# A change to a kernel

A Trainium2 kernel in raw Bass. Each change is traced through the code before it is run; then its result is given, and at the end why.

## The inputs

From the reference program:

~~~python
D_MODEL = 1024
BATCH = 1
SEQ = 1024
DEPTH = 2
DEC_BATCH = 1
DEC_SEQ = 32
PAST_LEN = 512
CHUNK = 64
N_EVEN = (DEPTH + 1) // 2
N_ODD = DEPTH // 2
SSM_WIDTH = D_MODEL // 2
SSM_GROUP = 16
SSM_GROUPS = SSM_WIDTH // SSM_GROUP
SSM_STATE = 64
DT_MIN = 1e-3
DT_MAX = 1e-1
HEAD_DIM = 64
N_HEADS = (D_MODEL // 2) // HEAD_DIM
N_KV_HEADS = 2
GQ = N_HEADS // N_KV_HEADS
WINDOW = 128
WINDOW_CHUNKS = WINDOW // CHUNK
ROPE_THETA = 10000.0
EVEN_IN = SSM_WIDTH + (N_HEADS + 2 * N_KV_HEADS) * HEAD_DIM
CONV_WIDTH = 3
N_MEM = 256
X_HEADS = 4
X_HEAD_DIM = D_MODEL // X_HEADS
D_FF = 2816
EPS = 1e-6
NEG = -1e30
kernel_name = 'hybrid_s5_swa_shortconv_stream_step'
F32 = jnp.float32
~~~

The reference program's inputs, by name, type and shape:

~~~text
x_prompt: float32 [1, 1024, 1024]
x_sample: float32 [1, 32, 1024]
mem_prompt: float32 [1, 256, 1024]
cache_win_k: float32 [1, 1, 128, 2, 64]
cache_win_v: float32 [1, 1, 128, 2, 64]
state_ssm_re: float32 [1, 1, 32, 64]
state_ssm_im: float32 [1, 1, 32, 64]
state_conv_mix: float32 [1, 1, 2, 1024]
state_conv_ffn: float32 [2, 1, 2, 2816]
cache_mem_k: float32 [2, 1, 256, 4, 256]
cache_mem_v: float32 [2, 1, 256, 4, 256]
norm_mix: float32 [2, 1024]
norm_xattn: float32 [2, 1024]
norm_ffn: float32 [2, 1024]
norm_final: float32 [1024]
w_in_even: float32 [1, 1024, 1280]
w_out_even: float32 [1, 1024, 1024]
ssm_a_re: float32 [1, 32, 64]
ssm_a_im: float32 [1, 32, 64]
ssm_log_dt: float32 [1, 32, 64]
ssm_b_re: float32 [1, 32, 64, 16]
ssm_b_im: float32 [1, 32, 64, 16]
ssm_c_re: float32 [1, 32, 16, 64]
ssm_c_im: float32 [1, 32, 16, 64]
ssm_d: float32 [1, 32, 16]
w_glu: float32 [1, 512, 512]
attn_sinks: float32 [1, 8]
w_in_odd: float32 [1, 1024, 3072]
conv_mix_w: float32 [1, 3, 1024]
w_out_odd: float32 [1, 1024, 1024]
xattn_wq: float32 [2, 1024, 1024]
xattn_wkv: float32 [2, 1024, 2048]
xattn_wo: float32 [2, 1024, 1024]
ffn_w_up: float32 [2, 1024, 5632]
ffn_conv_w: float32 [2, 3, 2816]
ffn_w_down: float32 [2, 2816, 1024]
~~~

## The kernel

This version passes the check below. Parts that the changes do not touch are left out, as marked.

~~~python
from contextlib import ExitStack
import numpy as np
import concourse.bass as bass
from concourse import mybir
F32, F32R, I32 = mybir.dt.float32, mybir.dt.float32r, mybir.dt.int32
ALU = mybir.AluOpType
ACT = mybir.ActivationFunctionType
AX = mybir.AxisListType
P = 128
D, KT = 1024, 8
SEQ, DEC = 1024, 32
NCH, CW = 3, 352
# ... lines 13 to 17 left out
CK, NCK = 8, SEQ // 8
CC = NCK + 1 + DEC // CK
NEG = -1e30
BLK = 1024
# ... lines 22 to 28 left out
N0, T0 = {}, {}
# ... lines 30 to 55 left out
    def __init__(self, sem, names, before=0, start=0):
        self.sem, self.n = sem, len(names)
        self.k = {x: start + before * len(names) + i + 1 for i, x in enumerate(names)}
    def at(self, name, i=0):
        return self.sem, i * self.n + self.k[name]
# ... lines 61 to 69 left out
def build(nc, a):
    with ExitStack() as ctx:
# ... lines 72 to 81 left out
            def put(name, shape, dt=F32):
                t = place(name, shape, dt, offset=pos[0])
                pos[0] += (4 * int(np.prod(shape[1:])) + 31) // 32 * 32
                assert pos[0] <= limit, (name, pos[0] - limit)
                return t
# ... lines 87 to 94 left out
        WR = place("WR", [P, 2, BLK])
        wh_off = cursor[0]
        WH = place("WH", [P, 2, BLK], F32R)
        WL = place("WL", [P, 2, BLK], F32R)
# ... lines 99 to 112 left out
        put = region(arena, end)
# ... lines 114 to 117 left out
        WX = place("WX", [P, 2, BLK], offset=hh_off)
        WHX = put("WHX", [P, 2, BLK], F32R)
        WLX = [put("WLX0", [P, BLK], F32R), place("WLX1", [P, BLK], F32R, offset=rstd_off + 4 * TW)]
        XR = place("XR", [P, KT, TW], offset=x_end - 4 * KT * TW)
        put = region(16512, xh_off)
# ... lines 123 to 128 left out
        q_off = arena + 4 * 4 * CK * CC
        put = region(q_off, q_off + 4 * 4 * TW)
        T3 = put("T3", [P, 16, 8, 16])
        BBR, BBI = put("BBR", [P, 16, 16]), put("BBI", [P, 16, 16])
        CRD, NCID = put("CRD", [P, 16, 32]), put("NCID", [P, 16, 32])
        BR, BI = put("BR", [P, 16, 16]), put("BI", [P, 16, 16])
        KR = place("KR", [P, 512], offset=q_off + 4 * (16 * P + 2 * 256 + 2 * 512))
        put = region(end - 4128, end)
        CR, CI = put("CR", [P, 16, 16]), put("CI", [P, 16, 16])
        DD = place("DD", [16, 512], offset=end - 4128)
        AS = put("AS", [P, 17, 16])
# ... lines 140 to 147 stand in the diff
        KB = put("KB", [P, 1408])
        VB = put("VB", [P, 11, P])
        SMX = put("SMX", [P, 2, 64])
        MASK = put("MASK", [P, 3, 256])
        ROT = put("ROT", [P, P])
        vtt_off = arena + 4 * (4 * CK * CC + 4 * TW + 2 * 1408 + 2 * 64 + 3 * 256 + P)
        VTT = put("VTT", [P, TW])
        KV2 = place("KV2", [P, 512], offset=vtt_off + 2048)
        put("QS", [P, 4, P])
        put("OS", [P, 512])
        put = region(hh_off, hh_end)
        COS, SIN = put("COS", [P, TW]), put("SIN", [P, TW])
        QR = put("QR", [P, 2, TW])
        UG = place("UG", [P, 32, CC], offset=arena)
        SB = place("SB", [P, 2, 8, 256], offset=wh_off)
        PT = place("PT", [P, 8, 2, P], offset=rstd_off)
        put = region(xh_off, x_end)
        BT = put("BT", [P, 2, 16, P])
        ER, EI = put("ER", [P, 16, NCK + 1]), put("EI", [P, 16, NCK + 1])
        HR, HI = put("HR", [P, 16, CC + 1]), put("HI", [P, 16, CC + 1])
        TM = put("TM", [P, 32, P])
        CM = [place("CM0", [P, 32, P], offset=xh_off), place("CM1", [P, 32, P], offset=xh_off + 4 * 32 * P)]
        TMR = place("TMR", [P, CK, 512], offset=hh_off)
        put = region(hh_off, hh_end)
        S1, S2 = put("S1", [P, 16, NCK + DEC // CK]), put("S2", [P, 16, NCK + DEC // CK])
        GY = place("GY", [P, 4, TW], offset=hh_off)
        put = region(arena + 4 * 4 * CK * CC, end)
        GH, GL = put("GH", [P, 4, TW], F32R), put("GL", [P, 4, TW], F32R)
        put = region(arena, end)
# ... lines 177 to 185 left out
        put = region(arena + 46 * 1024, end)
        C2, RSTD2 = put("C2", [P, TW]), put("RSTD2", [P, TW])
        put = region(arena, end)
# ... lines 189 to 194 left out
        PS = ctx.enter_context(nc.psum_tensor("PS", [P, 8, 512], F32))
# ... lines 196 to 211 left out
        def gcol(e, c):
            return GF[:, e, 2 + c * CW:2 + (c + 1) * CW]
        def tapc(e, c):
            return TAPF[:, e, c * CW:(c + 1) * CW]
# ... lines 216 to 238 left out
        tile_done = sem("tile_done")
# ... lines 240 to 244 left out
        par_vec, par_pe, par_act = (sem("par_" + x) for x in ("vec", "pe", "act"))
        c_ld, b_ld, d_ld = sem("par_c_load"), sem("par_b_load"), sem("par_d_load")
        zero_out, rot_out, cm_out, tm_out = sem("zeros_out"), sem("rotations_out"), sem("cm_out"), sem("tm_out")
# ... lines 248 to 260 left out
        add = {q: sem(f"add_{q}") for q in ADDS}
# ... lines 262 to 271 left out
        ivec = Steps(sem("inp_vec"), names)
# ... lines 273 to 276 left out
        aa_vec = Steps(sem("scores_vec"), ["s0", "s1", "s2", "s3", "max", "maxs", "neg", "ds"])
# ... lines 278 to 281 left out
        ssm_ld, cm_ld = sem("ssm_loads"), sem("ssm_cm_load")
        ssm_v, ssm_copy = sem("ssm_v"), sem("ssm_v_copied")
# ... lines 284 to 295 left out
        for l in (0, 1):
# ... lines 297 to 301 left out
            xv[l] = Steps(sem(f"x{l}_vec"), ["ql0", "ql1s", "ql1a", "ql1b"] + skew([("nm", 0), ("rc", 1), ("pn", 1), ("pl", 3)], 12,
# ... lines 303 to 309 left out
            xp[l] = Steps(sem(f"x{l}_pe"), skew([("S", 0), ("T", 2)], 11, {4: "Vs", 8: "Va"}, "Vb") + ["Vc"])
# ... lines 311 to 323 left out
        for l in (0, 1):
            fv0[l] = Steps(f_sems["first_vec"], ["prompt0", "gate0", "w0", "st0", "a0", "b0", "c0", "sp0", "sm0", "hid0", "prompt1", "gate1", "lo0",
                                                 "w1", "st1", "a1", "b1", "c1", "sp1", "sm1", "hid1", "lo1"], l)
# ... lines 327 to 329 left out
            vec = (["gU2", "gx0p", "gx0", "gU3", "gC22", "gr22", "gC11", "gx1p", "gx1", "gC12", "gr12", "gC21", "gr21"]
                   + [s + str(e) for e in (0, 1) for s in ("w", "st", "a", "b", "c")] + ["sp0", "sm0", "sp1", "sm1", "vU2", "vx0", "vU3", "vC22"])
# ... lines 332 to 343 left out
        for g in range(4):
            if g:
                mixer += [f"{g}C{x}" for x in PRODUCTS] + [f"{g}V{x}" for x in PRODUCTS] + [f"{g}d{o}" for o in range(KT)]
# ... lines 347 to 356 left out
        craw = {"g": Steps(f_raw[0], ["0B", "1V", "2C", "2D", "2B", "3V"]), "v": Steps(f_raw[2], ["1C", "1D", "1B", "2V", "3C", "3D", "3B"])}
# ... lines 358 to 361 left out
            return past(fraw["c"][j + second], 16 * craw[x].k[tag])
        steps = []
        taps = [[f"{x}{e}" for x in ("w", "st", "a", "b", "c")] for e in (0, 1)]
        for g in range(4):
            if g == 0:
                early = [x + "0" for x in ("ccp", "ccs", "cqp", "cqs", "zzp", "zzq", "zzs")] + taps[0] + ["sp0", "sm0"]
                early += [x + "1" for x in ("ccp", "ccs", "cqp", "cqs", "zzp", "zzq", "zzs")] + ["w1", "st1", "a1"]
            else:
                early = ["C" + x for x in ("U2", "x0p", "x0", "U3", "C22", "r22", "C11", "x1p", "x1", "C12", "r12", "C21", "r21")]
# ... lines 371 to 377 stand in the diff
                early += ["Bm22", "BC11", "lo02", "Bx1", "lo11", "lo00", "BC12", "hid0", "lo12", "BC21", "hid1", "lo01", "lo10"]
            steps += [f"{g}{x}" for x in early]
        cv = Steps(sem("c1_vec"), steps)
        steps = []
        for g in range(4):
            if g:
                steps += [f"{g}Cs1", f"{g}Vs1"]
            steps += [f"{g}{x}" for x in (("smp0", "na0", "nb0", "smp1", "na1", "nb1", "Bs1") if g else ("smp0", "na0", "nb0", "Bs1", "smp1", "na1", "nb1"))]
            steps += [f"3hi{x}" for x in ("02", "11", "00", "12", "01", "10")] if g == 3 else [f"{g}hi0", f"{g}hi1"]
        ca = Steps(sem("c1_act"), steps)
        cz = sem("c1_zeroed")
        st_out = {q: sem(f"{q}_state_out") for q in ("f0", "c1", "f1")}
        outs = sem("outputs")
        fin, last_tile = sem("fin_y"), sem("last_tiles")
        mark = {"R": 60, "H": 62, "S": 66, "inp": KT - 1}
        block = ctx.enter_context(nc.Block())
        @block.vector
        def _(dv):
# ... lines 396 to 415 left out
            step = chain(par_vec)
# ... lines 417 to 430 left out
            R = [AS[:, k, :] for k in range(17)]
# ... lines 432 to 480 left out
            def last_adds(ph, first_tile, nxt):
                for m in range(KT + 1):
                    if m < KT:
                        dv.wait_ge(tile_done, first_tile + m)
# ... lines 485 to 543 left out
            def readout_re():
                dv.wait_ge(rot_out, 32)
# ... lines 546 to 552 left out
                mark["C"] = do(dv.tensor_scalar(T2[:], T2[:], -1.0, None, ALU.mult))
# ... lines 554 to 589 left out
                mark["P"] = do(dv.tensor_tensor(PI[:], PI[:], T3[:], ALU.add))
# ... lines 591 to 596 left out
            for j, x in enumerate(INP):
                ps = pset(j % 2)
                if x != "VT":
                    dv.wait_ge(tile_done, T0["inp"] + j + 1)
# ... lines 601 to 605 left out
                if x == "Rq3":
                    dv.wait_ge(tm_out, 16 * CK)
                if x in ("k", "q0", "q1", "q2", "q3"):
                    if x == "q1":
                        dv.wait_ge(*ivec.at("rotS_k"))
                    if x in ("q2", "q3"):
                        dv.wait_ge(*ivec.at({"q2": "rot_q0", "q3": "rot_q1"}[x]))
                    dv.tensor_tensor(tiled(QR[:, QSLOT[x], :]), ps, tiled(RSTD[:]), ALU.mult).then_inc(ivec.sem, 1)
                elif x == "v":
                    dv.tensor_tensor(tiled(VTT[:]), ps, tiled(RSTD[:]), ALU.mult).then_inc(ivec.sem, 1)
                elif x[0] == "u":
# ... lines 617 to 620 left out
                    dv.tensor_tensor(tiled(LNV[:]), ps, tiled(RSTD[:]), ALU.mult).then_inc(ivec.sem, 1)
                elif x[0] == "R":
# ... lines 623 to 625 left out
                    dv.tensor_tensor(tiled(dst), ps, tiled(SIN[:]), ALU.mult).then_inc(ivec.sem, 1)
                    dv.wait_ge(*ivec.at(y))
                    dv.tensor_tensor(qr, qr, COS[:], ALU.mult).then_inc(ivec.sem, 1)
                    dv.wait_ge(*ivec.at("cos_" + y))
                    if y == "k":
                        dv.tensor_tensor(KB[:, P:P + SEQ], LNV[:, 0:SEQ], qr[:, 0:SEQ], ALU.add).then_inc(ivec.sem, 1)
                        dv.tensor_tensor(KB[:, 1280:1312], LNV[:, S0:TW], qr[:, S0:TW], ALU.add).then_inc(ivec.sem, 1)
                    else:
                        dv.tensor_tensor(dst, dst, qr, ALU.add).then_inc(ivec.sem, 1)
                if x == "u0":
                    rotations((1, 2, 4, 8, 16, 32))
                elif x == "u1":
                    mark["E"] = rotations((64,))
                    zero_pads()
                elif x == "u2":
                    input_weights()
                elif x == "u3":
                    powers_re()
                elif x == "Rk":
                    powers_im()
                elif x == "q0":
                    readout_re()
                elif x == "q1":
# ... lines 649 to 655 stand in the diff
                    dv.tensor_tensor(SMX[0:nj, z, 32:40], SMX[0:nj, z, 16:24], SMX[0:nj, z, 24:32], ALU.add).then_inc(ab_vec.sem, 1)
                    dv.wait_ge(*ab_vec.at("sum", j))
                    dv.reciprocal(SMX[0:nj, z, 48:56], SMX[0:nj, z, 32:40]).then_inc(ab_vec.sem, 1)
                if scores:
                    if not (isinstance(k, int) and k < 2):
                        dv.wait_ge(*ab_pe.at("PTd", k - 2))
                    for b in range(4):
                        dv.wait_ge(*aa_pe.at(f"S{b}", k))
                        dv.scalar_tensor_tensor(out=SB[0:nq, s].rearrange("p (a i g) k -> p a i g k", a=2, i=2)[:, b // 2, :, b % 2, :], in0=PS[0:nq, b, :].rearrange("p (h k) -> p h k", h=2),
# ... lines 665 to 672 stand in the diff
                    dv.tensor_scalar(SMX[0:nq, s, 8:16], SMX[0:nq, s, 0:8], -1.0, None, ALU.mult).then_inc(aa_vec.sem, 1)
                    dv.tensor_tensor(SMX[0:nq, s, 40:48], col("sink", 0, 8)[0:nq], SMX[0:nq, s, 0:8], ALU.subtract).then_inc(aa_vec.sem, 1)
                if values:
                    for b, nm in ((2, "PTc"), (3, "PTd")):
                        dv.wait_ge(*ab_pe.at(nm, j))
                        dv.tensor_copy(PT[:, 2 * b:2 * b + 2, :, 0:nj],
# ... lines 679 to 688 stand in the diff
                dv.wait_ge(ssm_rot, 12 + 6 * (t0 // 4))
                for lo, w, init in ((1, NCK, None), (NCK + 2, DEC // CK, ("h0_re", "h0_im"))):
                    for t in range(t0, t0 + 4):
                        for s, h, nm in ((S1, HR, 0), (S2, HI, 1)):
                            dv.tensor_tensor_scan(h[:, t, lo:lo + w], RHO8[:, t:t + 1].to_broadcast([P, w]), s[:, t, 0 if init is None else NCK:][:, 0:w],
                                                  col(init[nm], t) if init else 0.0, ALU.mult, ALU.add).then_inc(ssm_scan, 1)
            for k in range(1, 8):
                att(k, k % 2)
                if 3 <= k < 7:
                    scans(4 * (k - 3))
            att(8, 0, nq=DEC, kind=2)
            att(9, 1, scores=False)
            dv.wait_ge(*ab_act.at("YB", 8))
            dv.wait_ge(ssm_rot, mark["S"])
# ... lines 703 to 706 left out
            def out_add(c, tile):
                m = c % KT
                dv.wait_ge(tile_done, tile)
# ... lines 710 to 713 left out
            for c in range(16):
                out_add(c, T0["outb"] + c + 1)
# ... lines 716 to 725 left out
            for c in range(16, 24):
                out_add(c, T0["outa"] + c - 15)
            last_adds("out", T0["outa"] + 9, "x0")
            def cross(l, prev, nxt):
                q, v, ac, te = f"x{l}", xv[l], xa[l], xp[l]
                t0 = T0[q]
                def take(i, j, bank, tile):
                    if j % NCH == 2:
                        dv.wait_ge(tile_done, tile)
# ... lines 735 to 750 left out
                def attend(i, more=True):
                    tile = i * 10 + (t0 + 3)
                    for k in range(12):
                        t = k
                        if t < 9:
                            nq = query_tile(t)[0]
# ... lines 757 to 759 left out
                            dv.tensor_reduce(NX[0:nq, t % 3, 1:2], PS[0:nq, t % 2, 0:NMEM], AX.X, ALU.max, negate=True).then_inc(v.sem, 1)
                        t = k - 1
                        if 0 <= t < 9:
                            nq = query_tile(t)[0]
                            dv.wait_ge(*ac.at(f"ex{t}", i))
                            dv.reciprocal(NX[0:nq, t % 3, 3:4], NX[0:nq, t % 3, 2:3]).then_inc(v.sem, 1)
                            dv.wait_ge(*v.at(f"rc{t}", i))
                            dv.tensor_scalar(PX[0:nq, t % 3, :], PX[0:nq, t % 3, :], NX[0:nq, t % 3, 3:4], None, ALU.mult).then_inc(v.sem, 1)
                        t = k - 3
                        if 0 <= t < 9:
                            nq, c0, _ = query_tile(t)
                            dv.wait_ge(*(ac if more else xal[l]).at(f"ph{t}", i))
                            dv.tensor_tensor(HL[:, :, c0:c0 + nq], PS[:, 2 + t % 2, 0:NMEM].rearrange("p (d q) -> p d q", d=2)[:, :, 0:nq],
                                             HH[:, :, c0:c0 + nq].bitcast(F32), ALU.subtract).then_inc(v.sem, 1)
# ... lines 774 to 789 left out
                def round_(i):
                    attend(i)
                    for m in range(KT):
                        if m == 2:
                            split(i + 1)
                        dv.wait_ge(tile_done, i * 10 + (t0 + 5 + m))
# ... lines 796 to 798 left out
                dv.wait_ge(tile_done, t0 + 1)
# ... lines 800 to 804 left out
                for x, c in ORDER:
                    dv.wait_ge(*{"s": (xq[l], 1), "a": (xq[l], 2), "b": (tile_done, t0 + 2)}[x])
# ... lines 807 to 814 left out
            def conv_taps(s, e, wname, width, sname, i, filled, between=None, tiles=(GF, TAPF, FWF), f=None, tag=""):
# ... lines 816 to 822 left out
                dv.wait_ge(*s.at(filled, i))
# ... lines 824 to 836 left out
            def ffn(l, nxt):
# ... lines 838 to 842 left out
                def scale(s, e, i, made):
                    dv.wait_ge(*made)
                    dv.tensor_tensor(TAPF[:, e, 0:SEQ], TAPF[:, e, 0:SEQ], RSTD[:, 0:SEQ], ALU.mult).then_inc(s.sem, 1)
                    dv.tensor_tensor(TAPF[:, e, S0:TW], SMP[:, e, :], RSTD[:, S0:TW], ALU.mult).then_inc(s.sem, 1)
# ... lines 847 to 849 left out
                def gate(e, tile):
                    dv.wait_ge(tile_done, tile)
# ... lines 852 to 858 left out
                def hid(e, tile):
                    dv.wait_ge(tile_done, tile)
# ... lines 861 to 879 left out
                def low_piece(e, c, made):
                    dv.wait_ge(*made)
                    dv.tensor_tensor(chunk(HL[:, e, :], c), tapc(e, c), chunk(HH[:, e, :], c).bitcast(F32), ALU.subtract).then_inc(v.sem, 1)
                def group(g, last=False):
                    i = g - 1
                    def op(name, out, in0, in1, how, *needs):
                        for n in needs:
                            dv.wait_ge(*n)
                        dv.tensor_tensor(out, in0, in1, how).then_inc(v.sem, 1)
# ... lines 889 to 906 left out
                    def down_add(m):
                        dv.wait_ge(*te.at(f"d{m}", i))
                        if not first:
                            dv.wait_ge(add[q], g * 8 + (m - 15))
                        dv.tensor_tensor(tiled(X[:, m, :]), tiled(X[:, m, :]), pset(m % 2), ALU.add).then_inc(add[q], 1)
# ... lines 912 to 954 left out
            def final():
                def scale(c, o):
                    if o == 0:
                        dv.wait_ge(n_rs["fin"], 2 * c + 2)
                    x = token_chunk(X[:, o, :], c)
                    dv.scalar_tensor_tensor(out=x, in0=x, scalar=col("g_fin", o), in1=chunk(RSTD, c), op0=ALU.mult, op1=ALU.mult).then_inc(fin, 1)
# ... lines 961 to 973 left out
            def conv(nxt):
# ... lines 975 to 979 left out
                def op(out, in0, in1, how, *needs):
                    for n in needs:
                        dv.wait_ge(*n)
                    dv.tensor_tensor(out, in0, in1, how).then_inc(v.sem, 1)
# ... lines 984 to 988 left out
                def scale(g, e):
                    op(TAPF[:, e, 0:SEQ], TAPF[:, e, 0:SEQ], RSTD[:, 0:SEQ], ALU.mult, ac.at(f"{g}smp{e}"), v.at(f"{g}c{e}"))
                    op(TAPF[:, e, S0:TW], SMP[:, e, :], RSTD[:, S0:TW], ALU.mult)
                def taps(g, e, filled, between=None):
                    conv_taps(v, e, "cm_w", KT, "cm_s", 0, filled, between, tiles=tiles, f=g * 2 + e, tag=str(g))
                def plain(e):
                    dv.wait_ge(tile_done, t0 + 2 * e + 1)
# ... lines 996 to 1000 left out
                    dv.wait_ge(tile_done, t0 + 2 * e + 2)
# ... lines 1002 to 1013 left out
                def first_pair(g):
                    x = f"{g}C"
                    b = banks(x)
                    op(gcol(0, 1), gcol(0, 0), b["b2"], ALU.add, te.at(x + "P6"), ac.at(x + "s1"))
                    op(GF[:, 0, 2 + 2 * CW:2 + SEQ], b["x0"][:, 0:SEQ - 2 * CW], RSTD[:, 2 * CW:SEQ], ALU.mult, te.at(x + "X0"))
                    op(samples(0), b["x0"][:, CW - DEC:CW], RSTD[:, S0:TW], ALU.mult)
                    op(gcol(1, 0), gcol(0, 0), b["b2"], ALU.add, te.at(x + "P7"))
                    op(gcol(1, 1), gcol(1, 0), b["b3"], ALU.subtract, v.at(x + "U3"))
                    op(gcol(1, 1), gcol(1, 1), chunk(RSTD, 1), ALU.mult, v.at(x + "C22"))
                    op(gcol(0, 0), b["b1"], chunk(RSTD, 0), ALU.mult, te.at(x + "P2"))
# ... lines 1024 to 1029 left out
                def down_add(g, m):
                    dv.wait_ge(*te.at(f"{g}d{m}"))
                    if g > 1:
                        dv.wait_ge(add[q], g * 8 + (m - 15))
                    dv.tensor_tensor(tiled(X[:, m, :]), tiled(X[:, m, :]), pset(m % 2), ALU.add).then_inc(add[q], 1)
                def second_pair(g):
                    x = f"{g}V"
                    b = banks(x)
                    op(tapc(0, 1), tapc(0, 0), b["b2"], ALU.add, te.at(x + "P6"), ac.at(x + "s1"))
                    op(GF[:, 0, 2 + 2 * CW:2 + SEQ], b["x0"][:, 0:SEQ - 2 * CW], GF[:, 0, 2 + 2 * CW:2 + SEQ], ALU.mult, te.at(x + "X0"), v.at(f"{g}cqs1"))
                    op(samples(0), b["x0"][:, CW - DEC:CW], samples(0), ALU.mult)
                    op(tapc(1, 0), tapc(0, 0), b["b2"], ALU.add, te.at(x + "P7"))
                    op(tapc(1, 1), tapc(1, 0), b["b3"], ALU.subtract, v.at(x + "U3"))
                    op(gcol(1, 1), tapc(1, 1), gcol(1, 1), ALU.mult, v.at(x + "C22"))
                    op(gcol(0, 0), b["b1"], gcol(0, 0), ALU.mult, te.at(x + "P2"))
                    op(GF[:, 1, 2 + 2 * CW:2 + SEQ], b["x1"][:, 0:SEQ - 2 * CW], GF[:, 1, 2 + 2 * CW:2 + SEQ], ALU.mult, te.at(x + "X1"))
                    op(samples(1), b["x1"][:, CW - DEC:CW], samples(1), ALU.mult)
                    op(tapc(0, 1), tapc(0, 1), b["b3"], ALU.subtract, te.at(x + "P3"))
                    op(gcol(0, 1), tapc(0, 1), gcol(0, 1), ALU.mult, v.at(x + "C12"))
                    def last_piece(k):
                        if k == 0:
                            op(tapc(1, 0), tapc(1, 0), b["b4"], ALU.add, te.at(x + "P4"))
                            op(gcol(1, 0), tapc(1, 0), gcol(1, 0), ALU.mult, v.at(x + "C21"))
                        else:
                            down_add(g, 0)
                    taps(g, 0, f"{g}Vm12", last_piece)
                def low(g, e, made):
                    dv.wait_ge(*made)
                    dv.tensor_tensor(HL[:, e, :], TAPF[:, e, 0:TW], HH[:, e, :].bitcast(F32), ALU.subtract).then_inc(v.sem, 1)
                def low_piece(e, c, made):
                    dv.wait_ge(*made)
                    dv.tensor_tensor(chunk(HL[:, e, :], c), tapc(e, c), chunk(HH[:, e, :], c).bitcast(F32), ALU.subtract).then_inc(v.sem, 1)
# ... lines 1062 to 1083 stand in the diff
                    op(tapc(1, 2), b["x1"], tapc(1, 2), ALU.mult, te.at(x + "X1"))
                    if g == 3:
                        low_piece(1, 1, ac.at("3hi11"))
                        low_piece(0, 0, ac.at("3hi00"))
                    op(gcol(0, 1), gcol(0, 1), b["b3"], ALU.subtract, te.at(x + "P3"))
                    op(tapc(0, 1), gcol(0, 1), tapc(0, 1), ALU.mult, v.at(x + "C12"))
                    if g == 3:
                        low_piece(1, 2, ac.at("3hi12"))
                    op(gcol(1, 0), gcol(1, 0), b["b4"], ALU.add, te.at(x + "P4"))
                    op(tapc(1, 0), gcol(1, 0), tapc(1, 0), ALU.mult, v.at(x + "C21"))
# ... lines 1094 to 1101 left out
                taps(0, 0, "0zzs0")
                scale(0, 0)
# ... lines 1104 to 1113 left out
            ffn(0, "c1")
            conv("x1")
            cross(1, "c1", "f1")
# ... lines 1117 to 1119 left out
        def _(pe):
# ... lines 1121 to 1124 left out
            def tile_a(n, s, pset_i, kt=KT, lhs=None, H=XH, L=XL, wait_lo=True, split=None, rest=None):
# ... lines 1126 to 1136 left out
                mm.then_inc(tile_done, 1)
            def block_b(n, s, marks, H=HH, L=HL, k0=0):
                pe.wait_ge(w_lo, n + 1)
                for o in range(4):
# ... lines 1141 to 1148 left out
                    mm.then_inc(tile_done, 1)
            def norm_total(q, chunks):
                if chunks[0] == 0:
                    pe.wait_ge(n_sum[q], mark.get(q, KT))
# ... lines 1153 to 1159 left out
            def impulses():
                pe.wait_ge(par_vec, mark["P"])
# ... lines 1162 to 1166 left out
            def transposes():
                for ri in range(2):
                    for tq in range(4):
                        b = 6 + tq % 2
                        if 4 * ri + tq >= 2:
                            pe.wait_ge(par_act, 4 * ri + tq - 1)
# ... lines 1173 to 1175 left out
            def quad(part, q, first=False):
                for s in range(4):
# ... lines 1178 to 1196 left out
                    mm.then_inc(tile_done, 1)
# ... lines 1198 to 1205 left out
            for j, x in enumerate(INP):
# ... lines 1207 to 1211 left out
                if x == "VT":
                    pe.wait_ge(*ivec.at("v"))
# ... lines 1214 to 1217 left out
                    mm.then_inc(tile_done, 1)
                elif x[0] == "R":
                    pe.wait_ge(*ivec.at(x[1:]))
# ... lines 1221 to 1224 left out
                    mm.then_inc(tile_done, 1)
# ... lines 1226 to 1230 left out
            def read_out(g):
# ... lines 1232 to 1234 left out
                pe.matmul(o, CM[1][:, g, :], HI[:, t, 0:CC], start=False, stop=True).then_inc(ssm_y, 1)
# ... lines 1236 to 1251 left out
            def att(k, s, nq=P, values=True, scores=True, vb=None, pair=None):
                j, z, nj = k - 1, 1 - s, P if scores else DEC
                if scores:
                    if k:
                        pe.wait_ge(*aa_vec.at("s3", j))
                    else:
                        pe.wait_ge(*ivec.at("rot_q3"))
                        pe.wait_ge(zeroed, mark["Z"])
# ... lines 1260 to 1275 left out
                if not scores:
                    pe.wait_ge(ssm_rot, mark["H"])
# ... lines 1278 to 1308 left out
            def values(k):
# ... lines 1310 to 1312 left out
            pe.wait_ge(par_vec, mark["K"])
            transposes()
            pe.wait_ge(par_act, 8)
            pe.wait_ge(ug_in, 128)
            for x in ("sin_q2", "sin_q3"):
                pe.wait_ge(*ivec.at(x))
            att(0, 0, values=False)
            for t in range(16):
                for ri in range(2):
                    k = 2 * t + ri
                    if k >= 4:
                        pe.wait_ge(ssm_copy_i if ri else ssm_copy, t - 1)
# ... lines 1325 to 1327 left out
                    mm.then_inc(ssm_v, 1)
            pe.wait_ge(ssm_copy, 16)
# ... lines 1330 to 1344 left out
            for b in range(4):
                pe.wait_ge(*glu_vec.at(f"bl{2 * (b // 2) + 1}"))
                block_b(n + b, b % 2, [(add["out"], max(4 * b + o - 1, 1)) if 4 * b + o >= 2 else (ssm_act, 32) for o in range(4)],
                        H=XH if b >= 2 else HH, L=XL if b >= 2 else HL, k0=2 * (b // 2))
# ... lines 1349 to 1361 left out
            for b in range(4):
                pe.wait_ge(*glu_vec.at(f"lo{2 * (b // 2) + 1}"))
                block_b(n + b, b % 2, [(add["out"], 16 + 4 * b + o - 1) if 4 * b + o >= 2 else glu_act.at(f"sig{2 + o}") for o in range(4)],
                        H=XH, L=XL, k0=4 + 2 * (b // 2))
            def down_tile(s, o, ps, ready=None):
# ... lines 1367 to 1373 left out
                mm.then_inc(tile_done, 1)
            def cross(l):
# ... lines 1376 to 1385 left out
                def half_chunk(i, h):
# ... lines 1387 to 1395 left out
                    if h % 2:
                        mm.then_inc(tile_done if j % NCH == 2 else xc[l], 1)
                def attend(i, more=True):
# ... lines 1399 to 1404 left out
                    for k in range(11):
                        t = k
                        if t < 9:
                            nq, c0, st = query_tile(t)
# ... lines 1409 to 1423 left out
                        if 0 <= t < 9:
                            nq = query_tile(t)[0]
# ... lines 1426 to 1450 left out
                def first_output(nb, c):
# ... lines 1452 to 1456 left out
                    if c == 2:
                        mm.then_inc(tile_done, 1)
                def queries(nb):
                    for s in (0, 1):
                        pe.wait_ge(w_lo, nb + (s + 1))
                        pe.wait_ge(add["out" if l == 0 else "c1"], 31 + s)
# ... lines 1463 to 1465 left out
                    for x, c in ORDER:
# ... lines 1467 to 1471 left out
                        mm.then_inc(tile_done if x == "b" else xq[l], 1)
# ... lines 1473 to 1509 left out
            def ffn(l):
# ... lines 1511 to 1536 left out
                def group(g):
                    i = g - 1
                    first = isinstance(g, int) and g == 1
                    def pair(x, banks):
                        for name, op, bank, start, stop in (("P1", "A11", "b1", True, True), ("P5", "S1", "b3", True, True), ("P6", "S2", "b2", True, True),
# ... lines 1542 to 1544 left out
                            if x == "g":
                                if first:
# ... lines 1547 to 1550 left out
                                    if name in ("P5", "P6", "P7", "P4"):
                                        pe.wait_ge(*past(ft_lo[l], {"P5": 4, "P6": 5, "P7": 6, "P4": 8}[name]))
                                elif name in ("P1", "P6", "X0", "X1"):
                                    pe.wait_ge(*v.at({"P1": "vU3", "P6": "vx0", "X0": "vx1", "X1": "vC21"}[name], i - 1))
# ... lines 1555 to 1561 left out
                            if name == "P2":
                                pe.wait_ge(*ac.at(x + "s1", i))
                            if name == "P3":
                                pe.wait_ge(*v.at(x + "C22", i))
# ... lines 1566 to 1594 left out
            def tail_down(nb, q, base, first, second, bank, third, fourth):
# ... lines 1596 to 1614 left out
                piece(0, 1, 0, False).then_inc(tile_done, 1)
                piece(1, 1, 0, False).then_inc(tile_done, 1)
# ... lines 1617 to 1656 left out
            def conv():
# ... lines 1658 to 1683 left out
                def pair(x, free):
                    def at(name):
                        if name in free:
                            pe.wait_ge(*free[name])
                        if x == "0B" and name in ("P5", "P6", "P7", "P4"):
                            pe.wait_ge(*past(ft_lo["c"], {"P5": 4, "P6": 5, "P7": 6, "P4": 8}[name]))
# ... lines 1690 to 1700 left out
                    pe.wait_ge(*ac.at(x + "s1"))
# ... lines 1702 to 1704 left out
                    pe.wait_ge(*v.at(x + "C22"))
# ... lines 1706 to 1738 left out
        def _(sp):
# ... lines 1740 to 1758 left out
            for ri in range(2):
                for q in range(2):
                    sp.dma_start(pair_rows(ri, q, 1 - q), a["zeros"][0:64].rearrange("p (t m) -> p t m", t=16)).then_inc(zero_out, 16)
            for j in range(CK - 1):
                r = 16 * (7 - j)
                sp.dma_start(a["tm"][0:r, j, :], a["zeros"][0:r, 0:512]).then_inc(zero_out, 16)
# ... lines 1765 to 1769 left out
            def ffn_stream(l, skipped):
# ... lines 1771 to 1777 left out
                def group(g, more):
# ... lines 1779 to 1783 left out
                    sp.dma_start(LNV[:, 0:BLK], block(g, 1)).then_inc(raw[2][0], 16)
# ... lines 1785 to 1790 left out
                    sp.dma_start(LNV[:, 0:BLK], block(g, 3)).then_inc(raw[2][0], 16)
# ... lines 1792 to 1800 left out
            def mixer_stream():
                n, r, lo = N0["c1"], N0["c1"] + KV_LATER + PAIRED, flo["c"]
# ... lines 1803 to 1805 left out
                def load(x, half, block):
                    buf = (WR[:, half, :] if x == "g" else LNV[:, 0:BLK] if half == 0 else RA[:])
# ... lines 1808 to 1814 left out
                for g in (1, 2, 3):
                    b = 8 * g - 2
                    x, y = MIXER_SLOTS[f"{g}C"], MIXER_SLOTS[f"{g}V"]
# ... lines 1818 to 1824 left out
                    load(y, 0, b + 3)
                    load(y, 1, b + 6)
                    sp.wait_ge(*lo.at(f"{g}CS4"))
                    load(x, 0, b + 1)
                    load(x, 1, b + 2)
                    sp.wait_ge(*lo.at(f"{g}D1"))
                    load(x, 0, b + 4)
                    sp.wait_ge(*lo.at(f"{g}D3"))
                    load(x, 1, b + 7)
                sp.wait_ge(*lo.at("3VS4"))
# ... lines 1835 to 1856 stand in the diff
            for p in range(3, 8):
                sp.wait_ge(k2_done, p - 2)
                kv_load(p)
            sp.wait_ge(ssm_rot, mark["R"])
            sp.dma_start(CM[1][:].rearrange("p g m -> p (g m)"), a["cm"][:, 1]).then_inc(cm_ld, 16)
            sp.wait_ge(k2_done, 8)
            for m in range(KT):
                sp.dma_start(X[:, m, :], a["x"][:, m, :]).then_inc(x_back, 16)
            stream(N0["outb"] + 2, N0["outb"] + 4)
            sp.wait_ge(ssm_act, 32)
            for j in range(CK):
                sp.dma_start(a["yj"].rearrange("g c j k -> j c g k")[j], UG[16 * j:16 * j + 16, :, :]).then_inc(y_out, 16)
            sp.wait_ge(y_out, 16 * CK)
            sp.dma_start(UJ[:].rearrange("p t j c -> p t (j c)"), a["yj"].rearrange("(t g) c j k -> (g c) t (j k)", g=8)).then_inc(y_in, 16)
            stream(N0["outb"] + 4, N0["f0"] + 4)
# ... lines 1872 to 1881 left out
        def _(pool):
# ... lines 1883 to 1910 left out
            pool.wait_ge(ssm_copy, 16)
            pool.wait_ge(ssm_copy_i, 16)
            for t, lo, w, so in parts:
                hr, hi = HR[:, t, lo:lo + w], HI[:, t, lo:lo + w]
                er, ei = ER[:, t, 1:w + 1], EI[:, t, 1:w + 1]
                s1, s2 = S1[:, t, so:so + w], S2[:, t, so:so + w]
# ... lines 1917 to 1922 left out
            for x, (t, lo, w, so) in enumerate(parts[1:] + parts[:1]):
                pool.wait_ge(ssm_scan, 2 + 16 * min(x + 1, 4))
                hr, hi = HR[:, t, lo:lo + w], HI[:, t, lo:lo + w]
                er, ei = ER[:, t, 1:w + 1], EI[:, t, 1:w + 1]
                s1, s2 = S1[:, t, so:so + w], S2[:, t, so:so + w]
# ... lines 1928 to 1953 left out
            def ffn_blocks(l):
# ... lines 1955 to 2015 left out
                for k0, k1 in ((0, 3), (3, 4)):
                    src = LNV[:].rearrange("p (k c) -> p k c", k=3) if k0 == 0 else RA[:, 0:CW].unsqueeze(1)
                    pool.tensor_tensor(XL[:, k0:k1, CW:2 * CW], src, XH[:, k0:k1, CW:2 * CW].bitcast(F32), ALU.subtract).then_inc(ft_lo[l][0], 1)
# ... lines 2019 to 2024 left out
            def mixer_blocks():
# ... lines 2026 to 2076 left out
                for k0, k1 in ((0, 3), (3, 4)):
                    src = LNV[:].rearrange("p (k c) -> p k c", k=3) if k0 == 0 else RA[:, 0:CW].unsqueeze(1)
                    pool.tensor_tensor(XL[:, k0:k1, CW:2 * CW], src, XH[:, k0:k1, CW:2 * CW].bitcast(F32), ALU.subtract).then_inc(ft_lo["c"][0], 1)
# ... lines 2080 to 2118 left out
        def _(act):
# ... lines 2120 to 2122 left out
            def step(n, s, tiles):
                act.wait_ge(tile_done, tiles)
                hi_block(n + 2, s)
            def norm_tile(q, m, x_final):
                act.wait_ge(*x_final)
                if q == "inp":
                    act.activation(SQN[:, m, :], XR[:, m, :], ACT.Square).then_inc(n_act[q].sem, 1)
                    act.activation(XH[:, m, :], XR[:, m, :], ACT.Copy, scale=col(GAIN[q], m)).then_inc(n_act[q].sem, 1)
# ... lines 2131 to 2135 left out
                if q != "fin":
                    act.activation(XH[:, m, :], X[:, m, :], ACT.Copy, scale=col(GAIN[q], m)).then_inc(n_act[q].sem, 1)
            def rstd(q):
                for c in range(NCH):
                    act.wait_ge(n_tot[q], c + 1)
                    act.activation(chunk(LNV[:], c), PS[:, 6 + c % 2, 0:CW], ACT.Ln, bias=EPSC[:], scale=1.0 / D).then_inc(n_rs[q], 1)
                act.wait_ge(n_rs[q], 3)
                for c in range(NCH):
                    act.activation(chunk(RSTD[:], c), chunk(LNV[:], c), ACT.Exp, scale=-0.5).then_inc(n_rs[q], 1)
# ... lines 2145 to 2151 left out
            def kv_block(part, q, s):
                act.wait_ge(tile_done, q * 4 + (s + 1))
# ... lines 2154 to 2164 left out
            def input_powers():
                act.wait_ge(tile_done, T0["outb"])
                for k in range(8):
                    act.wait_ge(par_pe, k + 1)
                    act.activation(BT[:, k // 4, 4 * (k % 4):4 * (k % 4) + 4, :].rearrange("p t c -> p (t c)"),
                                   PS[:, 6 + k % 2, :], ACT.Copy).then_inc(par_act, 1)
# ... lines 2171 to 2174 left out
            for t, nm in ((CR, "c_re"), (CI, "c_im")):
                act.dma_start(t[:], a[nm]).then_inc(c_ld, 16)
# ... lines 2177 to 2194 left out
            for t, nm in ((BR, "b_re"), (BI, "b_im")):
                act.dma_start(t[:], a[nm]).then_inc(b_ld, 16)
# ... lines 2197 to 2201 left out
            for j, x in enumerate(INP):
# ... lines 2203 to 2208 left out
                if x == "VT":
                    s = j % 2
                    act.wait_ge(tile_done, T0["inp"] + j + 1)
                    act.wait_ge(zeroed, mark["Z"])
                    act.activation(VB[:, 1:9, :].rearrange("p (b s) c -> p b (s c)", b=2), PS[:, 3 * s:3 * s + 2, :], ACT.Copy).then_inc(iact.sem, 1)
                    act.activation(VB[0:DEC, 10, :], PS[0:DEC, 3 * s + 2, 0:P], ACT.Copy).then_inc(iact.sem, 1)
                if x == "u3":
                    act.wait_ge(par_vec, mark["E"])
                    for d, t in ((a["er"], ERP), (a["ei"], EIP)):
                        act.dma_start(d, t[:]).then_inc(rot_out, 16)
# ... lines 2219 to 2222 left out
                if x == "Rq0":
                    act.wait_ge(par_vec, mark["C"])
                    act.dma_start(DD[:], a["d_diag"]).then_inc(d_ld, 16)
                    for ri, t in enumerate((T1, T2)):
                        for h in range(2):
                            act.dma_start(pair_rows(ri, h, h), t[64 * h:64 * h + 64].rearrange("p t j h -> p t (j h)")).then_inc(cm_out, 16)
                if x == "q3":
                    act.wait_ge(par_vec, mark["K"])
                    for i in range(CK):
                        r = 16 * (7 - i)
                        act.dma_start(a["tm"][r:P, i, :], KR[0:P - r, :]).then_inc(tm_out, 16)
                if x[0] == "u":
                    t = int(x[1])
                    act.wait_ge(*ivec.at(x))
                    act.activation(UJ[:, t, :, 0:NCK], LNV[:, 0:SEQ].rearrange("p (c j) -> p j c", j=CK), ACT.Copy).then_inc(iact.sem, 1)
                    act.activation(UJ[:, t, :, NCK + 1:CC], LNV[:, S0:TW].rearrange("p (c j) -> p j c", j=CK), ACT.Copy).then_inc(iact.sem, 1)
# ... lines 2239 to 2241 left out
                if x == "q1":
                    act.wait_ge(*ivec.at("rotS_k"))
# ... lines 2244 to 2260 left out
            def att(k, s, nq=P, values=True, scores=True):
                j, z, nj = k - 1, 1 - s, P if scores else DEC
                if values:
                    for b, nm in enumerate(("PTa", "PTb")):
                        act.wait_ge(*ab_pe.at(nm, j))
                        act.activation(PT[:, 2 * b:2 * b + 2, :, 0:nj], PS[:, 4 + b, :].rearrange("p (h k q) -> p h k q", h=2, k=2)[:, :, :, 0:nj],
                                       ACT.Copy).then_inc(ab_act.sem, 1)
                if scores:
                    act.wait_ge(*aa_vec.at("ds", k))
                    for h in range(8):
                        act.activation(SB[0:nq, s, h, :], SB[0:nq, s, h, :], ACT.Exp, bias=SMX[0:nq, s, 8 + h:9 + h],
                                       accum_out=SMX[0:nq, s, 16 + h:17 + h]).then_inc(aa_act.sem, 1)
                    act.activation(SMX[0:nq, s, 24:32], SMX[0:nq, s, 40:48], ACT.Exp).then_inc(aa_act.sem, 1)
                if values:
                    act.wait_ge(*ab_pe.at("PV", j))
                    act.nop(nofuse=True)
                    act.activation(Q[:, :, S0:TW] if not scores else queries(j), PS[:, 6, 0:4 * nj].rearrange("p (j q) -> p j q", j=4),
                                   ACT.Copy).then_inc(ab_act.sem, 1)
                if scores:
                    if k:
                        kv_evac(k - 1)
                    act.wait_ge(*ab_vec.at("rec", k))
                    for h in range(8):
                        act.activation(SB[0:nq, s, h, :], SB[0:nq, s, h, :], ACT.Copy, scale=SMX[0:nq, s, 48 + h:49 + h]).then_inc(ab_act.sem, 1)
            input_powers()
            for k in range(1, 32, 2):
                act.wait_ge(ssm_v, k + 1)
                act.activation(HI[:, k // 2, 1:CC + 1], PS[:, 4 + k % 4, 0:CC], ACT.Copy).then_inc(ssm_copy_i, 1)
# ... lines 2289 to 2296 left out
            for g in range(32):
                act.wait_ge(ssm_y, 1 + g)
                act.activation(UG[:, g, :], PS[:, g % 8, 0:CC], ACT.Copy).then_inc(ssm_act, 1)
                if g in (11, 19):
                    j = (g - 11) // 8
                    act.wait_ge(*ab_act.at("YB", 8))
                    act.wait_ge(ssm_rot, mark["S"])
# ... lines 2304 to 2324 left out
            for o in range(4):
                act.wait_ge(tile_done, T0["glu"] + o + 1)
# ... lines 2327 to 2333 left out
            def last_norm(ph, n, t, nxt, whole=None):
                for b in range(2):
                    for m in range(4 * b, 4 * b + 4):
                        if whole and m == 6:
                            act.wait_ge(tile_done, whole)
# ... lines 2339 to 2345 left out
            def cross(l, nxt):
# ... lines 2347 to 2365 left out
                def attend(i, more=True):
# ... lines 2367 to 2370 left out
                    for k in range(11):
                        t = k
                        if t < 9:
                            nq = query_tile(t)[0]
                            act.wait_ge(*v.at(f"nm{t}", i))
                            if t >= 3:
                                act.wait_ge(*te.at(f"T{t - 3}", i))
                            act.activation(PX[0:nq, t % 3, :], PS[0:nq, t % 2, 0:NMEM], ACT.Exp, bias=NX[0:nq, t % 3, 1:2], scale=1.0,
                                           accum_out=NX[0:nq, t % 3, 2:3]).then_inc(ac.sem, 1)
                        t = k - 2
                        if 0 <= t < 9:
                            nq, c0, _ = query_tile(t)
# ... lines 2383 to 2416 left out
            def ffn(l, nxt):
# ... lines 2418 to 2428 left out
                def high_piece(e, c, made):
                    act.wait_ge(*made)
                    act.activation(chunk(HH[:, e, :], c), tapc(e, c), ACT.Copy).then_inc(ac.sem, 1)
# ... lines 2432 to 2442 left out
                for j, h, c in ((2, 0, 1), (0, 0, 0), (1, 4, 1)):
                    for k in range(4):
                        act.activation(TR[:, j, k, :], chunk(X[:, h + k, :], c), ACT.Copy, scale=col(GAIN[q], h + k)).then_inc(ft_hi[l][0], 1)
# ... lines 2446 to 2512 left out
                act.wait_ge(*ac.at("nb1", 9))
# ... lines 2514 to 2519 left out
            def final():
                def root(c):
                    act.wait_ge(n_tot["fin"], c + 1)
                    act.activation(chunk(LNV[:], c), PS[:, 6 + c % 2, 0:CW], ACT.Ln, bias=EPSC[:], scale=1.0 / D).then_inc(n_rs["fin"], 1)
                    act.wait_ge(n_rs["fin"], 2 * c + 1)
                    act.activation(chunk(RSTD[:], c), chunk(LNV[:], c), ACT.Exp, scale=-0.5).then_inc(n_rs["fin"], 1)
# ... lines 2526 to 2563 left out
                    act.activation(out, PS[:, BANKS[MIXER_BANKS[x]]["b1"], 0:CW], ACT.Copy).then_inc(ac.sem, 1)
# ... lines 2565 to 2698 left out
    def put(name, x):
        c, n = COLS[name]
        cols[:, c:c + n] = x.reshape(P, n)
    for nm, key in (("mix", "norm_mix"), ("x", "norm_xattn"), ("f", "norm_ffn")):
# ... lines 2703 to 2711 left out
    for nm, key in (("a_re", "ssm_a_re"), ("a_im", "ssm_a_im"), ("log_dt", "ssm_log_dt")):
# ... lines 2713 to 2784 left out
~~~

## The check

Each version is built for the chip and then run in the instruction-level simulator with its race detector on. The run must end, and the outputs must be finite and agree with the reference within bounds. A version can fail by a data race, a semaphore race, a deadlock, NaN or inf, wrong values, a read of memory that it has not written, or a refusal by the build. The simulator fills memory that was never written with NaN and refuses most reads of bytes that still belong to an earlier tile. The race detector takes semaphore waits and drains, with what follows from them, as order. Queue order serves between TensorE's matmuls and transposes, except in the row-tile case below; on another engine it does not order a compute instruction's write after an earlier compute instruction's read, whatever the distance. It also counts as data races, when nothing orders them, two engines on one PSUM bank and 32-partition quadrant, reads included; two matmuls from different row tiles of one tiling mode into one bank and quadrant; and two Pool instructions in which different Q7 cores both read or both write the same 16 partitions, the cores being counted from each operand's start partition. A wait on an engine's compute instruction covers its earlier compute instructions. Most reads of SBUF or PSUM bytes last written under another tensor's name are refused, padding included.

## Change 1, to the kernel above

~~~diff
--- before.py
+++ after.py
@@ -140,8 +140,9 @@
         ASI = put("ASI", [P, 16], I32)
         AR = put("AR", [P, 16, 9])
         put = region(16512, xh_off)
+        later = [put(f"WK{x}", [P, BLK]) for x in range(2, 6)]
         MR2 = put("MR2", [P, KT, NMEM])
-        WK = [put(f"WK{x}", [P, BLK]) for x in range(6)]
+        WK = [put(f"WK{x}", [P, BLK]) for x in range(2)] + later
         put = region(arena, end)
         UJ = put("UJ", [P, 4, CK, CC])
         Q = put("Q", [P, 4, TW])
@@ -371,7 +372,7 @@
                 early += ["cqp0", "cqs0", "cqp1", "cqs1"]
                 early += ["V" + x for x in ("U2", "x0p", "x0", "U3", "C22", "m22", "C11", "x1p", "x1", "C12", "m12")] + ["w0", "st0", "a0", "VC21", "Vm21", "b0", "c0"]
                 early += ["w1", "st1", "a1"]
-            early += ["b1", "c1"] + (["sp0", "sm0"] if g else []) + ["sp1", "sm1", "BU2", "Bx0", "BU3", "BC22"]
+            early += ["b1", "c1", "sp0", "sm0", "sp1", "sm1", "BU2", "BU3", "BC22", "Bx0"] if g else ["BU2", "b1", "c1", "BU3", "BC22", "Bx0", "sp1", "sm1"]
             if g < 3:
                 early += ["Bm22", "BC11", "Bx1", "BC12", "hid0", "BC21", "hid1", "lo0", "lo1"]
             else:
@@ -649,7 +650,7 @@
                     readout_im()
                 elif x == "Rq0":
                     impulse_rows()
-            def att(k, s, nq=P, kind=1, values=True, scores=True):
+            def att(k, s, nq=P, kind=1, values=True, scores=True, between=None):
                 j, z, nj = k - 1, 1 - s, P if scores else DEC
                 if values:
                     dv.wait_ge(*aa_act.at("esink", j))
@@ -665,8 +666,12 @@
                                                 scalar=0.125, in1=MASK[0:nq, kind, :].unsqueeze(1).to_broadcast([nq, 2, 256]),
                                                 op0=ALU.mult, op1=ALU.add).then_inc(aa_vec.sem, 1)
                 if scores:
+                    if between:
+                        between(0, 12)
                     dv.wait_ge(*aa_vec.at("s3", k))
                     dv.tensor_reduce(SMX[0:nq, s, 0:8], SB[0:nq, s], AX.X, ALU.max).then_inc(aa_vec.sem, 1)
+                    if between:
+                        between(12, 20)
                     dv.wait_ge(*aa_vec.at("max", k))
                     dv.tensor_tensor(SMX[0:nq, s, 0:8], SMX[0:nq, s, 0:8], col("sink", 0, 8)[0:nq], ALU.max).then_inc(aa_vec.sem, 1)
                     dv.wait_ge(*aa_vec.at("maxs", k))
@@ -679,10 +684,12 @@
                                        PS[:, 2 + b, :].rearrange("p (h k q) -> p h k q", h=2, k=2)[:, :, :, 0:nj]).then_inc(ab_vec.sem, 1)
             dv.memset(HR[:, :, 0], 0.0).then_inc(ssm_scan, 1)
             dv.memset(HI[:, :, 0], 0.0).then_inc(ssm_scan, 1)
-            att(0, 0, kind=0, values=False)
-            for k in range(0, 32, 2):
-                dv.wait_ge(ssm_v, k + 1)
-                dv.tensor_copy(HR[:, k // 2, 1:CC + 1], PS[:, 4 + k % 4, 0:CC]).then_inc(ssm_copy, 1)
+            def real_copies(k0, k1):
+                for k in range(k0, k1, 2):
+                    dv.wait_ge(ssm_v, k + 1)
+                    dv.tensor_copy(HR[:, k // 2, 1:CC + 1], PS[:, 4 + k % 4, 0:CC]).then_inc(ssm_copy, 1)
+            att(0, 0, kind=0, values=False, between=real_copies)
+            real_copies(20, 32)
             dv.wait_ge(ssm_ld, 48)
             dv.tensor_copy(TM[:].rearrange("p g (j h) -> p j g h", j=CK), TMR[:].rearrange("p j (g h) -> p j g h", g=32)).then_inc(tm_made, 1)
             def scans(t0):
@@ -1062,22 +1069,26 @@
                 def third_pair(g, filled):
                     x = f"{g}B"
                     b = banks(x)
+                    def first_sum():
+                        op(gcol(0, 1), gcol(0, 0), b["b2"], ALU.add, te.at(x + "P6"), ac.at(x + "s1"))
                     if g:
-                        taps(g, 1, filled, lambda k: down_add(g, 1 + k))
+                        down_add(g, 1)
+                        taps(g, 1, filled, lambda k: down_add(g, 2 + k))
+                        down_add(g, 4)
                         scale(g, 0)
-                        for m in range(3, 6):
-                            down_add(g, m)
+                        down_add(g, 5)
                         scale(g, 1)
-                        for m in (6, 7):
-                            down_add(g, m)
+                        down_add(g, 6)
+                        down_add(g, 7)
+                        first_sum()
                     else:
-                        taps(g, 1, filled)
-                        scale(g, 1)
-                    op(gcol(0, 1), gcol(0, 0), b["b2"], ALU.add, te.at(x + "P6"), ac.at(x + "s1"))
-                    op(tapc(0, 2), b["x0"], tapc(0, 2), ALU.mult, te.at(x + "X0"), v.at(f"{g}sm0"))
+                        taps(g, 1, filled, lambda k: None if k else first_sum())
                     op(gcol(1, 0), gcol(0, 0), b["b2"], ALU.add, te.at(x + "P7"), v.at(f"{g}c1"))
                     op(gcol(1, 1), gcol(1, 0), b["b3"], ALU.subtract, v.at(x + "U3"))
-                    op(tapc(1, 1), gcol(1, 1), tapc(1, 1), ALU.mult, v.at(x + "C22"), ac.at(f"{g}nb1"))
+                    op(tapc(0, 2), b["x0"], tapc(0, 2), ALU.mult, te.at(x + "X0"), v.at(f"{g}sm0"))
+                    if g == 0:
+                        scale(g, 1)
+                    op(tapc(1, 1), gcol(1, 1), tapc(1, 1), ALU.mult, v.at(x + "C22") if g else v.at("0sm1"), ac.at(f"{g}nb1"))
                     op(tapc(0, 0), b["b1"], tapc(0, 0), ALU.mult, te.at(x + "P2"))
                     if g == 3:
                         low_piece(0, 2, ac.at("3hi02"))
@@ -1835,22 +1846,23 @@
                 for s in (0, 1):
                     sp.dma_start(WR[:, s, :], a["w"][r + 30 + s]).then_inc(w_raw[s], 16)
             stream(N0["inp"] + 2, N0["outb"] + 2)
-            sp.wait_ge(tile_done, T0["outb"])
-            sp.wait_ge(rot_out, 32)
-            for t, nm in ((TMR, "tm"), (ER, "er"), (EI, "ei")):
-                if nm == "tm":
-                    sp.wait_ge(*ivec.at("rot_q3"))
-                    sp.wait_ge(par_vec, mark["C"])
-                    sp.wait_ge(tm_out, 16 * CK)
-                    sp.wait_ge(zero_out, 16 * 11)
-                sp.dma_start(t[:], a[nm]).then_inc(ssm_ld, 16)
-            sp.wait_ge(par_act, 8)
-            sp.wait_ge(cm_out, 64)
             def kv_load(p):
                 for b in range(2):
                     sp.dma_start(WK[2 * (p % 3) + b][:], a["w"][KV_LATER + 2 * p + b]).then_inc(k2_ld[p % 3], 16)
+            sp.wait_ge(rot_out, 32)
+            sp.wait_ge(par_vec, mark["C"])
+            sp.wait_ge(cm_out, 64)
             sp.dma_start(MR2[:], a["memT"]).then_inc(m2_ld, 16)
-            for p in range(3):
+            kv_load(0)
+            sp.wait_ge(tile_done, T0["outb"])
+            for t, nm in ((ER, "er"), (EI, "ei")):
+                sp.dma_start(t[:], a[nm]).then_inc(ssm_ld, 16)
+            sp.wait_ge(*ivec.at("rot_q3"))
+            sp.wait_ge(tm_out, 16 * CK)
+            sp.wait_ge(zero_out, 16 * 11)
+            sp.dma_start(TMR[:], a["tm"]).then_inc(ssm_ld, 16)
+            sp.wait_ge(par_act, 8)
+            for p in (1, 2):
                 kv_load(p)
             sp.wait_ge(ssm_v, 32)
             sp.dma_start(CM[0][:].rearrange("p g m -> p (g m)"), a["cm"][:, 0]).then_inc(cm_ld, 16)
~~~

### Trace

1. The diff, hunk by hunk.
- Region 16512: WK2 to WK5 come first, then MR2, then WK0 and WK1.
- c1 step names: for g=0 the tail becomes BU2, b1, c1, BU3, BC22, Bx0, sp1, sm1. For g>0 it becomes b1, c1, sp0, sm0, sp1, sm1, BU2, BU3, BC22, Bx0.
- Vector `att` gains `between`, called before and after the max reduce.
- `real_copies` splits the HR copies: 0..12 and 12..20 inside att(0), 20..32 after it. Touches PSUM banks 4 and 6, HR, ssm_copy.
- `third_pair`: new order of down_add, scale, first_sum, x0 and m22.
- SP: MR2 and kv_load(0) move ahead of `tile_done`; ER and EI load before TMR; kv_load(1) and (2) stay behind `par_act` 8.

2. Space. WK is 4096 bytes per partition and MR2 is 8·256·4 = 8192. WK2..5 occupy 16512..32896, MR2 32896..41088, WK0 and WK1 41088..49280. The total of 32768 is the old one, so the assertion in `put` sees the same end. The list is `[WK0, WK1] + [WK2..WK5]`, so the index still equals the name.

3. Step names against issue order, g=0. `taps(g, 1, filled, lambda k: None if k else first_sum())` calls its callback at k=0 and k=1. `second_pair` fixes where: its k=0 piece emits VC21 and Vm21, and the names read `"a0", "VC21", "Vm21", "b0", "c0"`. So k=0 falls between a and b. Here the names read a1, BU2, b1, c1, and the code emits a1, first_sum (U2), b1, c1. Next come gcol(1,0) (BU3), gcol(1,1) (BC22), tapc(0,2) (Bx0), scale (sp1, sm1), tapc(1,1) (Bm22) and tapc(0,0) (BC11). All match.

4. Step names, g>0. down_add increments `add[q]`, not c1_vec, so it takes no name. The rest runs w1, st1, a1, b1, c1, scale 0, scale 1, U2, U3, C22, x0, m22. The list agrees. The down_add calls run m = 1; 2 and 3 in the callback; 4; 5; 6; 7. Ascending and each once, so `g * 8 + (m - 15)` still counts rightly.

5. Does the early first_sum for g=0 overwrite GF that taps still read? It writes gcol(0,1), GF row e=0. Taps e=1 read row 1. The row-0 reader is c0, and `scale(0, 0)` earlier on the same engine carries `v.at(f"{g}c{e}")`, a wait on c0. Closed by that wait. gcol(1,0) is row 1 and keeps its `v.at(f"{g}c1")`.

6. Can first_sum block for ever between a1 and b1? It needs te P6 and ac 0Bs1. The Act list for g=0 is smp0, na0, nb0, Bs1, smp1, so Bs1 follows only e=0 steps on Act. Its own wait line and the PE `free` table are left out; nothing printed ties either to b1 or c1.

7. Does m22 still follow its inputs? It reads gcol(1,1) from C22 and tapc(1,1) from sp1. For g=0 it waits `0sm1`, which now follows C22, and a wait covers earlier instructions of the engine. For g>0 C22 follows sm1, so `v.at(x + "C22")` covers both. x0 keeps `sm0`. For g=0, U3 and C22 now precede scale 1's wait on smp1: they write tokens 0 to 703, while the sample columns start at SEQ. Act's smp1, na1 and nb1 operand lines are left out; the printed column ranges show no clash with samples.

8. Does att(0) with copies inside it deadlock? Vector issues s0..s3, then waits ssm_v 1, 3, ..., 11, then after max 13, ..., 19. PE issues att(0) scores (at k=0 it waits on ivec rot_q3 and zeroed), then the t loop. At t=2, k=4 waits ssm_copy 1 and k=5 waits ssm_copy_i 1. At t=9, ssm_copy 8 is reached by copies already issued in the two `between` calls, and ssm_copy_i 8 comes from Act. If Act ran its att(0) first it would wait `ds`, behind these copies. Act's printed order is `input_powers()` followed at once by the odd-k loop, and att is only defined above that. So Act feeds the odd copies without needing ds. The last ones: k=30 needs ssm_v 31, PE at t=15 needs ssm_copy 14, given by k=28 in `real_copies(20, 32)`. It advances.

9. PSUM and HR. Vector reads banks 4 and 6 (k even), Act banks 5 and 7. PE reuses bank 4+k%4 after the matching copy. Scores lie in banks 0 to 3. The HR zero column is written before att(0) in both versions, and each copy follows ssm_v, which PE raises after its earlier reads. max still waits s3 and maxs still waits max, with ssm_copy on a separate semaphore.

10. Early loads: do MR2 and WK0/WK1 land on live bytes? The region's other tenants are on lines left out. The SP waits are `rot_out` 32 (the ERP and EIP stores), `mark["C"]` (the last T2 scaling) and `cm_out` 64 (Act's four stores out of T1 and T2). The transposes' inputs live until `par_act` 8, and only WK2..5, 16384 bytes, stay behind that wait. The split at 32896 fits two 8192-byte tiles of [16, 8, 16] released late and two released by cm_out. The addresses themselves are not printed.

11. Removed cover for ER and EI. They formerly followed rot_q3, tm_out and zero_out as well. They lie 16384 bytes above xh_off, over XH, which the input matmuls read; `tile_done` T0["outb"] still precedes them, and rot_out orders the DRAM source. TMR at hh_off lies over COS, SIN and QR; it keeps rot_q3, tm_out and zero_out. ssm_ld still totals 48 and vector waits all 48, as the Trainium skill's DMA page asks, since intermediate counts identify nothing.

12. Does the earlier SP wait block something? `stream(N0["inp"] + 2, N0["outb"] + 2)` is already issued; Act issues the rot and cm stores out of input steps fed by that stream. No cycle appears. kv_load(3) reuses WK0 and WK1 after k2_done 1, as its slot needs. The consumers of m2_ld and k2_ld[0] may now start sooner; their waits are left out.

13. Weighing. Counts and names agree, and the copies cannot cycle. The riskiest new access is the DMA into MR2, WK0 and WK1 ahead of `par_act` 8; the line `sp.wait_ge(cm_out, 64)` closes it, with the hidden region layout as the remaining doubt. A race there would be the first fault. The forecast is a pass.

Verdict before the run: it passes the check (chance of passing: 77 in 100).

### Result

The version passed the check. It also gave the right result on a Trainium2 chip.

## Why change 1 passed

A near version failed with a data race:

~~~text
RaceCondition: Single-core race (core 0)
READ(TAPF_152) without proper synchronization with prior op WRITE(TAPF_152) which is DVE instruction #1306, but this READ is only synchronized with DVE instructions through #1304.
Prior Instruction I-2310 : DVE TensorTensor wait:S[c1_vec]>=27 out=[dt.float32@TAPF_152_set+1058:[[2116, 128], [1, 1024]]] in=[dt.float32@TAPF_152_set+1058:[[2116, 128], [1, 1024]], dt.float32@RSTD_57_set:[[1056, 128], [1, 1024]]] op=AluOpType.mult  update:S[c1_vec]++1
[cut]
~~~

From that version to this one:

~~~diff
--- before.py
+++ after.py
@@ -1089,5 +1089,5 @@
                     if g == 0:
                         scale(g, 1)
-                    op(tapc(1, 1), gcol(1, 1), tapc(1, 1), ALU.mult, v.at(x + "C22"), ac.at(f"{g}nb1"))
+                    op(tapc(1, 1), gcol(1, 1), tapc(1, 1), ALU.mult, v.at(x + "C22") if g else v.at("0sm1"), ac.at(f"{g}nb1"))
                     op(tapc(0, 0), b["b1"], tapc(0, 0), ALU.mult, te.at(x + "P2"))
                     if g == 3:
~~~

The rule comes from the check, the code and the message: on one engine, a read of freshly written bytes needs a semaphore wait that reaches the writer, or an explicit drain between them. The Trainium skill likewise says that a VectorE read-after-write with nothing between can be stale, and names a semaphore as one cure.

In group 0, `scale(g, 1)` now runs after C22 and Bx0. It writes row 1 of TAPF. The next `op` reads `tapc(1, 1)`, columns 352 to 703 of that row. This version waits there on `v.at("0sm1")`. By the printed names `0BC22` is c1_vec 29, `0Bx0` 30, `0sp1` 31 and `0sm1` 32, so the wait covers both scale writes.

The near version waited on `v.at(x + "C22")`, value 29. Its message fits: the prior write, I-2310, waits c1_vec>=27, which is `0c1`, and multiplies 1024 columns at element 1058 of TAPF by RSTD, so it is sp1. It is DVE #1306, and the read was synchronized only through #1304, two instructions earlier, which is C22. The cut text hides the reader; it is likely the m22 multiply, the line that differs.

Before the change, `scale(g, 1)` preceded the sums, so waiting on C22 covered it. For g>0 it still does, and the line keeps C22 there. The passing version also ran correctly on the chip. The near version's chip behaviour is not run.

The trace in hindsight. The forecast was right. Step 7 decided it: "For g=0 it waits `0sm1`, which now follows C22".

Step 8 has a false count: ssm_copy 14 is "given by k=28 in `real_copies(20, 32)`". The fourteenth copy is k=26; k=28 is the fifteenth. Both lie in that call, so the absence of a cycle stands.

Step 13 ranked the early MR2 and WK loads as riskiest, though the near run failed at the m22 read that step 7 had closed. Steps 6, 7, 10 and 12 rested partly on left-out lines: the PE free table, Act's na1 and nb1 operands, the region layout, and the consumers of m2_ld and k2_ld. The pass settles those doubts for the simulator; the chip run gave the right result.

To carry over. When a write is moved past the instruction whose semaphore value a later same-engine reader waits on, recount that value against the step list and check that it still reaches the moved write.
